# A change to a kernel

A Trainium2 kernel in raw Bass. Each change is traced through the code before it is run; then its result is given, and at the end why.

## The inputs

From the reference program:

~~~python
D_MODEL = 1024
BATCH = 1
SEQ = 512
DEPTH = 1
CHUNK = 64
D_MIX = D_MODEL
D_GMLP = D_MIX // 2
GMLP_GROUPS = 4
GMLP_GROUP_DIM = D_GMLP // GMLP_GROUPS
GMLP_BLOCK = 128
D_SB = D_MIX - D_GMLP
SB_HEADS = 8
SB_HEAD_DIM = D_SB // SB_HEADS
SB_QBLOCK = 128
N_EXPERTS = 64
TOP_K = 8
N_GROUPS = 8
TOPK_GROUPS = 4
D_EXPERT = D_MODEL // 4
D_SHARED = D_EXPERT
ROUTED_SCALE = 2.5
EPS = 1e-6
D_IN = 2 * D_GMLP + 3 * D_SB
kernel_name = 'hybrid_gmlp_stickbreak_moe_block'
_drawn_inputs = setup_inputs
def setup_inputs(seed: int = 0) -> dict:
    key = jax.random.key(seed)
    ks = jax.random.split(key, 24)
    n = lambda k, shape, s: jax.random.normal(k, shape, jnp.float32) * s
    L, D, E, F = DEPTH, D_MODEL, N_EXPERTS, D_EXPERT
    return {
        'x': n(ks[0], (BATCH, SEQ, D), 1.0),
        'c': n(ks[1], (BATCH, D), 1.0),
        'w_ada': n(ks[2], (L, D, 6 * D), 0.5 * D ** -0.5),
        'b_ada': n(ks[3], (L, 6 * D), 0.02),
        'g_pre_mix': 1.0 + n(ks[4], (L, D), 0.02),
        'w_in': n(ks[5], (L, D, D_IN), D ** -0.5),
        'ln_sgu_g': 1.0 + n(ks[6], (L, D_GMLP), 0.02),
        'ln_sgu_b': n(ks[7], (L, D_GMLP), 0.02),
        'w_spatial': n(ks[8], (L, GMLP_GROUPS, GMLP_BLOCK, GMLP_BLOCK), GMLP_BLOCK ** -0.5),
        'b_spatial': 1.0 + n(ks[9], (L, GMLP_GROUPS, GMLP_BLOCK), 0.1),
        'g_branch': 1.0 + n(ks[10], (L, D_MIX), 0.02),
        'w_out': n(ks[11], (L, D_MIX, D), D_MIX ** -0.5),
        'g_post_mix': 1.0 + n(ks[12], (L, D), 0.02),
        'g_pre_ffn': 1.0 + n(ks[13], (L, D), 0.02),
        'w_router': n(ks[14], (L, D, E), D ** -0.5),
        'router_bias': n(ks[15], (L, E), 0.01),
        'w_gate': n(ks[16], (L, E, D, F), D ** -0.5),
        'w_up': n(ks[17], (L, E, D, F), D ** -0.5),
        'w_down': n(ks[18], (L, E, F, D), F ** -0.5),
        'ws_gate': n(ks[19], (L, D, D_SHARED), D ** -0.5),
        'ws_up': n(ks[20], (L, D, D_SHARED), D ** -0.5),
        'ws_down': n(ks[21], (L, D_SHARED, D), D_SHARED ** -0.5),
        'g_post_ffn': 1.0 + n(ks[22], (L, D), 0.02),
    }
def setup_inputs(seed=0):
    import zlib
    import numpy as np
    out = dict(_drawn_inputs(seed))
    spreads = {}
    factors = {'g_pre_mix': 3.143,
     'ln_sgu_g': 6.824,
     'ln_sgu_b': 7.047,
     'g_branch': 4.027,
     'g_post_mix': 3.784,
     'g_post_ffn': 8.0}
    for name, (base, spread) in spreads.items():
        noise = np.random.default_rng([zlib.crc32(name.encode()), seed]).standard_normal(out[name].shape)
        drawn = base * np.exp(spread * noise) if base else spread * noise
        out[name] = __import__('jax').numpy.asarray(drawn.astype(out[name].dtype))
    for name, factor in factors.items():
        out[name] = (out[name] * factor).astype(out[name].dtype)
    return out
~~~

## The kernel

This version passes the check below. Parts that the changes do not touch are left out, as marked.

~~~python
from contextlib import ExitStack
import concourse.bass as bass
from concourse import mybir
F32 = mybir.dt.float32
F32R = mybir.dt.float32r
BF16 = mybir.dt.bfloat16
I32 = mybir.dt.int32
ALU = mybir.AluOpType
ACT = mybir.ActivationFunctionType
AX_X = mybir.AxisListType.X
P = 128
D = 1024
T = 512
TT = T // P
# ... lines 15 to 19 left out
HEADS = 8
HD = 64
CHUNK = 64
E = 64
# ... lines 24 to 32 left out
BANK = 512
# ... lines 34 to 39 left out
def block_kernel(nc, x, c, w_ada, b_ada, g_pre_mix, w_in, ln_sgu_g, ln_sgu_b, w_spatial, b_spatial,
                 g_branch, w_out, g_post_mix, g_pre_ffn, w_router, router_bias, w_gate, w_up,
                 w_down, ws_gate, ws_up, ws_down, g_post_ffn, out):
    with ExitStack() as ctx:
        def sem(name):
            return ctx.enter_context(nc.semaphore(name))
# ... lines 46 to 56 left out
        acc = at("acc", [P, 2, D], F32, 16 * KB)
        grow = at("grow", [P, D], F32, 24 * KB)
# ... lines 59 to 73 left out
        h2t = at("h2t", [P, KD, T], F32, 120 * KB)
        vv = at("vv", [P, TT, 512], F32, 128 * KB)
        wsd = at("wsd", [P, KF, D], F32, 40 * KB)
        ga1 = at("ga1", [P, D], F32, 0)
# ... lines 78 to 99 left out
        scores = at("scores", [P, TT, E], F32, 184 * KB)
# ... lines 101 to 128 left out
        ones = small("ones", [P, P], F32)
# ... lines 130 to 179 left out
        ps = ctx.enter_context(nc.psum_tensor("ps", [P, 8 * BANK], F32))
        def bank(b, n=1):
            return ps[:, b * BANK:(b + n) * BANK]
# ... lines 183 to 189 left out
        row_in = sem("row_in")
        grow_in = sem("grow_in")
        ada_in = [sem(f"ada_in{s}") for s in range(ADA_SLOTS)]
        sh_mm = sem("sh_mm")
        sh_ok = sem("sh_ok")
        ada_used = sem("ada_used")
# ... lines 196 to 218 left out
        row_ok = sem("row_ok")
# ... lines 220 to 233 left out
        og_lo = sem("og_lo")
# ... lines 235 to 254 left out
        h2_tr = sem("h2_tr")
        h2_ev = sem("h2_ev")
# ... lines 257 to 310 left out
        wg_v = w_gate.rearrange("e (p k) f -> e p (k f)", k=KD)
        wu_v = w_up.rearrange("e (p k) f -> e p (k f)", k=KD)
        wd_v = w_down.rearrange("e (p k) n -> e p (k n)", k=KF)
# ... lines 314 to 322 stand in the diff
        COLG = [2 * DG, 2 * DG + 512, 2 * DG + 1024, DG, 0]
        PIECES = 2 * len(COLG)
        H1_BANK = [0, 1, 2, 3, 4, 5, 6, 4]
# ... lines 326 to 331 stand in the diff
        OV = 2 * BANK
        ZOFF = {3: 0, 2: 512, 0: 896, 1: 1024}
        ZW = {t: P * (t + 1) for t in range(TT)}
# ... lines 335 to 344 left out
        def _(sp):
            sp.dma_start(c_col[:, :], c.rearrange("(p k) -> p k", k=KD)).then_inc(c_in, 16)
            for t in range(TT):
                sp.dma_start(xs[:, t, :], x[t * P:(t + 1) * P, :]).then_inc(x_in[t], 16)
            def load_win(i):
                g, h = i // 2, i % 2
                sp.dma_start(wraw[:, i % 2], win_v[:, KH * h:KH * (h + 1), COLG[g]:COLG[g] + 512])\
                  .then_inc(win_first[i], 16)
            for n in range(4 * len(CHUNKS)):
                g, q = ada_piece(n)
# ... lines 355 to 372 stand in the diff
            for j in range(KH):
                sp.dma_start(woraw[:, 2 * j:2 * j + 2, :], wo_v[:, 2 * j:2 * j + 2, :]).then_inc(wo_in[j], 16)
            def load_gate_up(e, s):
                sp.dma_start(raw[:, s, 0, :], wg_v[bass.ds(e, 1)].rearrange("e p f -> p (e f)")).then_inc(wg_in[s], 16)
                sp.dma_start(raw[:, s, 1, :], wu_v[bass.ds(e, 1)].rearrange("e p f -> p (e f)")).then_inc(wu_in[s], 16)
            def load_down(e, s):
                sp.dma_start(rawd[:, s].rearrange("p k n -> p (k n)"), wd_v[bass.ds(e, 1)].rearrange("e p f -> p (e f)"))\
                  .then_inc(wd_in[s], 16)
            for t in range(TT):
                sp.wait_ge(h2_ok, t + 1)
                sp.dma_start(h_rows[t * P:(t + 1) * P, :], h2p[:, t % 2].rearrange("p k q -> p (k q)"))\
# ... lines 384 to 387 left out
            def split_done(b):
                if isinstance(b, int) and b == 0:
                    sp.wait_ge(lo_pool, 2)
                else:
                    sp.wait_ge(lo_dve, b * 2)
            split_done(0)
            load_gate_up(2, 0)
            sp.wait_ge(sdn_mm, TT)
# ... lines 396 to 398 left out
            def refill(i, s, e, e_down):
                split_done(num(*after(i, s, -2)))
                load_gate_up(e, s)
                sp.wait_ge(dn_mm, num(*after(i, s, -3)))
                load_down(e_down, s)
            with sp.Fori(2, E // 2) as i:
                for s in range(SLOTS):
                    refill(i, s, num(i, s), num(i - 1, s))
            sp.wait_ge(over_ok, 1)
            m = sp.value_load(npair[0:1, 0:1], min_val=0, max_val=OVER // 2)
            with sp.If(m > 0):
                with sp.Fori(E // 2, m + E // 2) as i:
                    for s in range(SLOTS):
                        e = sp.value_load(eid[0:1, bass.ds(num(i, s), 1)], min_val=0, max_val=E - 1)
                        e_down = sp.value_load(eid[0:1, bass.ds(num(i - 1, s), 1)], min_val=0, max_val=E - 1)
                        refill(i, s, e, e_down)
            for s in range(SLOTS):
                e_down = sp.value_load(eid[0:1, bass.ds(m * 2 + (E - 2 + s), 1)], min_val=0, max_val=E - 1)
                sp.wait_ge(dn_mm, m * 2 + (E - 3 + s))
                load_down(e_down, s)
            for s in range(SLOTS):
                sp.wait_ge(scattered[s], m * 16 + 16 * (E // 2))
            for t in range(TT):
                for g in range(2):
                    sp.dma_start(yall[:, t, 4 * g:4 * g + 4], y_v[t][:, 4 * g:4 * g + 4]).then_inc(y_in[2 * t + g], 16)
            for t in range(TT):
                for hf in range(2):
                    cols = slice(hf * 512, (hf + 1) * 512)
                    sp.wait_ge(out_ok, 2 * t + hf + 1)
                    sp.dma_start(out[t * P:(t + 1) * P, cols], xs[:, t, cols]).then_inc(out_done, 16)
            sp.wait_ge(out_done, 16 * 2 * TT)
        @block.gpsimd
        def _(gp):
# ... lines 432 to 440 left out
            gp.memset(ones[:, :], 1.0)
# ... lines 442 to 484 left out
            gp.wait_ge(o_mm, HEADS)
# ... lines 486 to 531 left out
            with gp.If(n > 0):
                with gp.Fori(0, n) as j:
                    e = gp.value_load(eid[0:1, bass.ds(j + E, 1)], min_val=0, max_val=E - 1)
                    gp.tensor_tensor(posb[:, :, bass.ds(j + E, 1)].rearrange("p t b -> p (t b)"),
                                     posb[:, :, bass.ds(e, 1)].rearrange("p t b -> p (t b)"),
                                     offs[:, bass.ds(j, 1)].to_broadcast([P, TT]), ALU.add).then_inc(fill_step, 1)
# ... lines 538 to 555 left out
        def _(ac):
            A = nc.scalar.activation
# ... lines 558 to 562 left out
            def load(dst, src):
                ac.dma_start(dst, src).then_inc(vec_in, 16)
            def load_row(dst, src):
                ac.dma_start(dst, src).then_inc(row_in, 16)
# ... lines 567 to 571 left out
            A(sc_col[:, :], c_col[:, :], ACT.Silu).then_inc(sc_ok, 1)
            roots = [0]
            def take_root(st, c0=0, c1=TT):
                roots[0] += 1
                ac.wait_ge(var_ok, roots[0])
                A(root[:, st, c0:c1], var[:, st, c0:c1], ACT.Sqrt).then_inc(root_ok, 1)
            for t in range(TT):
                ac.wait_ge(x_in[t], 16)
                ins = A(junk[:, :], xs[:, t, :], ACT.Square, accum_out=stat[:, ST_X, t:t + 1])
# ... lines 581 to 583 left out
            for t in range(TT):
                A(z1[:, t].rearrange("p k q -> p q k"), xs[:, t, :].rearrange("p (q k) -> p q k", k=KD),
                  ACT.Copy, scale=rs[:, ST_X, t:t + 1]).then_inc(z_ok, 1)
            def piece_high(i):
# ... lines 588 to 593 left out
                A(wphi[:, i % 2], wraw[:, i % 2], ACT.Copy).then_inc(wphi_ok, 1)
            ac.wait_ge(sh_mm, 4)
            A(sh_row[:, :], bank(5, 2)[0:1, :], ACT.Copy).then_inc(sh_ok, 1)
            piece_high(0)
            ac.wait_ge(ab_ok, 1)
            for k in range(KD):
                ac.wait_ge(h1_tr, k + 1)
                if k >= 2:
                    ac.wait_ge(h1_dve, k - 1)
# ... lines 603 to 608 stand in the diff
                    if g == 0:
                        ins = A(qt[:, m, :], src, ACT.Copy, scale=HD ** -0.5)
                    elif g == 1:
                        ins = A(kt[:, m, :], src, ACT.Copy)
                    elif g == 2:
                        ins = A(vv[:, m, :], src, ACT.Copy)
                    else:
                        ins = A(v_sb[:, m, :], src, ACT.Gelu_apprx_tanh, accum_out=stat[:, ST_VS, m:m + 1])
                    ins.then_inc(proj_ev, 1)
            def u_out(n):
                ac.wait_ge(u_mm, n + 1)
                A(u_sb[:, n, :], bank(6 + n % 2), ACT.Gelu_apprx_tanh).then_inc(u_ev, 1)
            def og_out(n):
                if n == 0:
                    ac.wait_ge(rs_g_ok, 1)
                ac.wait_ge(g_mm, n + 1)
                t, hf = n // 2, n % 2
                A(og[:, t, hf * 512:(hf + 1) * 512], bank(6 + n % 2), ACT.Copy, scale=rs[:, ST_G, t:t + 1])\
# ... lines 627 to 632 stand in the diff
                if h >= 1:
                    ac.wait_ge(att_ok, h)
                A(rest[:, :], ps[:, 0:1280], ACT.Sigmoid, scale=-1.0).then_inc(beta_ok, 1)
            def weights_out(h):
# ... lines 637 to 639 left out
                A(at_sb[:, :], ps[:, AT0:AT0 + 1280], ACT.Copy).then_inc(a_ok, 1)
            def pair_out(ct):
                ac.wait_ge(o_mm, 2 * ct + 2)
                if ct >= 2:
                    ac.wait_ge(o_lo, ct)
                A(sq[:, :] if ct else sqacc[:, :], bank(5), ACT.Square)
                A(mixhi[1][:, ct, :], bank(5), ACT.Copy, scale=gb[:, 4 + ct:5 + ct]).then_inc(o_ev, 1)
            def wo_high(j):
                ac.wait_ge(wo_in[j], 16)
                A(wohi[:, 2 * j:2 * j + 2, :], woraw[:, 2 * j:2 * j + 2, :], ACT.Copy).then_inc(wohi_ok, 1)
            def gated_out(k):
                ac.wait_ge(og_tr, k + 1)
                A(mixhi[0][:, k, :], bank(6 + k % 2), ACT.Copy, scale=gb[:, k:k + 1]).then_inc(og_ev, 1)
# ... lines 653 to 655 left out
            ac.wait_ge(ada_used, 4)
            load_row(lng[:, :], ln_sgu_g.partition_broadcast(P))
            load_row(lnb[:, :], ln_sgu_b.partition_broadcast(P))
            load_row(ga1[:, :], b_ada[GA1 * D:(GA1 + 1) * D].partition_broadcast(P))
            load_row(a2[:, :], b_ada[SC2 * D:(SC2 + 1) * D].partition_broadcast(P))
            load_row(b2[:, :], b_ada[SH2 * D:(SH2 + 1) * D].partition_broadcast(P))
            load_row(ga2[:, :], b_ada[GA2 * D:(GA2 + 1) * D].partition_broadcast(P))
            load_row(rb[:, :], router_bias.partition_broadcast(P))
            ac.dma_start(grow[:, :], g_post_mix.partition_broadcast(P)).then_inc(grow_in, 16)
            piece_high(3)
# ... lines 666 to 674 stand in the diff
            sigmoids(0)
            ac.wait_ge(vmean_ok, 1)
            for t in range(TT):
                ins = A(junk_v[:, :], v_sb[:, t, :], ACT.Square, accum_out=stat[:, ST_V, t:t + 1])
# ... lines 679 to 683 left out
            u_out(2)
            weights_out(0)
            u_out(3)
            sigmoids(2)
# ... lines 688 to 693 stand in the diff
            weights_out(2)
            gated_out(2)
            gated_out(3)
            ac.wait_ge(og_ok, GROUPS)
            for t in range(TT):
# ... lines 699 to 717 stand in the diff
                if t >= 1:
                    ac.wait_ge(sact_ok, t)
                A(sg[:, :], bank(SH_BANK[t])[:, 0:F], ACT.Silu).then_inc(ssg_ok, 1)
            def shared_evac(t):
# ... lines 722 to 724 left out
                A(sht[:, t % 2], bank(6)[:, 0:F].rearrange("p (k q) -> p k q", k=KF), ACT.Copy)\
                    .then_inc(sat_ev, 1)
            def shared_rows(t):
                ac.wait_ge(sdn_mm, t + 1)
                A(ysh[t][:, :], bank(4, 2), ACT.Copy).then_inc(sdn_ev, 1)
            def high(i, s, half):
# ... lines 731 to 736 left out
                A(whi[:, s, :, cols], raw[:, s, :, cols], ACT.Copy).then_inc(hi_ok, 1)
            def squares_s(t):
                ac.wait_ge(wo_o, t + 1)
                A(junk_s[:, :], og[:, t, :], ACT.Square, accum_out=stat[:, ST_S, t:t + 1]).then_inc(sumsq, 1)
            def squares_o(t):
                ac.wait_ge(wo_x, t + 1)
                A(junk_o[:, :], xs[:, t, :], ACT.Square, accum_out=stat[:, ST_O, t:t + 1]).then_inc(sumsq, 1)
            def rows_out(t):
                ac.wait_ge(h2_tr, t + 1)
                A(h2t[:, :, t * P:(t + 1) * P], bank(S_BANK[t], 2).rearrange("p (k q) -> p k q", k=KD), ACT.Copy)\
                    .then_inc(h2_ev, 1)
            def silu(i, s):
                ac.wait_ge(gu_mm, num(i, s) + 1)
                A(sg[:, :], bank(GU_BANK[s])[:, 0:F], ACT.Silu).then_inc(silu_ok, 1)
            def ht_high(i, s):
                ac.wait_ge(ht_tr, num(i, s) + 1)
                A(hthi[s][:, :, :], bank(0, 2).rearrange("p (k q) -> p k q", k=KD), ACT.Copy).then_inc(hthi_ok, 1)
            def act_rows(i, s):
                ac.wait_ge(at_tr, num(i, s) + 1)
                A(actt[:, :, :], bank(3)[:, 0:F].rearrange("p (k q) -> p k q", k=KF), ACT.Copy).then_inc(actt_ok, 1)
            def y_out(i, s):
# ... lines 758 to 760 left out
                A(ysb[s][:, :], bank(4, 2), ACT.Copy).then_inc(y_ok, 1)
# ... lines 762 to 775 left out
                squares_o(t)
                if t >= 1:
                    rows_out(t - 1)
            take_root(ST_O, TT - 1, TT)
            shared_silu(0)
            rows_out(TT - 1)
            ac.wait_ge(lg_mm, 1)
            A(scores[:, :, :], ps[:, 2 * BANK:2 * BANK + TT * E].rearrange("p (t e) -> p t e", t=TT),
              ACT.Sigmoid).then_inc(sig_ok, 1)
            shared_evac(0)
            shared_silu(1)
            high(0, 0, 0)
            high(0, 0, 1)
            shared_rows(0)
            shared_evac(1)
# ... lines 791 to 818 left out
            A(root[:, ST_O, 0:1], ones[:, 0:1], ACT.Sqrt).then_inc(root_set, 1)
            ac.wait_ge(root_set, 1)
            for t in range(TT):
                ac.wait_ge(ysum_ok, t + 1)
                A(junk[:, :], yall[:, t, 3, :], ACT.Square, accum_out=stat[:, ST_S, t:t + 1]).then_inc(sumsq, 1)
                take_root(ST_S, t, t + 1)
        @block.tensor
        def _(pe):
            mm = pe.matmul
# ... lines 828 to 834 left out
            def shift_row(n):
                _, q = ada_piece(n)
                pe.wait_ge(ada_in[ADA_SLOT[n]], 16 * ada_count(n))
                for r in range(2):
                    k = 2 * q + r
                    for hf in range(2):
                        ins = mm(bank(5 + hf)[0:1, :], sc_col[:, k:k + 1], ada[ADA_SLOT[n]][:, r, hf * 512:(hf + 1) * 512],
                                 start=(k == 0), stop=(k == KD - 1))
                ins.then_inc(sh_mm, 1)
            pe.wait_ge(sc_ok, 1)
            for n in range(FIRST // 2):
# ... lines 846 to 851 left out
            for k in range(KD):
                ins = mm(ps[:, 7 * BANK + KD + k:7 * BANK + KD + k + 1], shifts[:, k, :], ones[0:1, 0:1],
# ... lines 854 to 856 left out
            cols = acc[:, 0, :].rearrange("p (q k) -> p k q", k=KD)
            for k in range(KD):
                ins = mm(ps[:, 7 * BANK + k:7 * BANK + k + 1], cols[:, k, :], ones[:, 0:1], start=True, stop=True)
            ins.then_inc(mod_mm, 1)
            for k in range(5, KD - 1):
                h1_transposes(k)
            pe.wait_ge(h1_act, H1_BANK[KD - 1] + 1)
# ... lines 864 to 873 stand in the diff
                g, h = i // 2, i % 2
                pe.wait_ge(wplo_dve, i + 1)
                pe.wait_ge(wplo_pool, i + 1)
                if i < 2:
                    pe.wait_ge(h1_dve, KH * (i + 1))
                for m in range(4):
                    if h == 0 and g >= 1:
                        pe.wait_ge(proj_ev, 4 * (g - 1) + m + 1)
                    for k in range(KH):
                        wh, wl = wphi[:, i % 2, k, :], wplo[:, i % 2, k, :]
                        hh, hl = h1hi[:, KH * h + k, :], h1lo[:, KH * h + k, :]
                        for n, (w, x_) in enumerate(((wh, hh), (wl, hh), (wh, hl))):
                            if g < 2:
                                st, mv = w[:, m * P:(m + 1) * P], x_
                            else:
                                st, mv = x_[:, m * P:(m + 1) * P], w
                            ins = mm(bank(m), st, mv, start=(h == 0 and k == 0 and n == 0),
# ... lines 891 to 899 stand in the diff
                    pe.wait_ge(wplo_pool, i + 1)
                    h = i % 2
                    for k in range(KH):
# ... lines 903 to 905 left out
                        for j, (w, x_) in enumerate(((wh, hh), (wl, hh), (wh, hl))):
                            ins = mm(bank(6 + n % 2), x_, w, start=(h == 0 and k == 0 and j == 0),
                                     stop=(h == 1 and k == KH - 1 and j == 2))
                ins.then_inc(u_mm, 1)
            def mix(g):
# ... lines 911 to 916 left out
                mm(bank(6 + g % 2), wspt[:, g, :], v_sb[:, :, g * P:(g + 1) * P], start=True, stop=True)\
                    .then_inc(mixed_mm, 1)
            def gated_tr(k):
                if k < 2:
                    pe.wait_ge(og_ok, 3 + k)
                else:
                    pe.wait_ge(og_lo, k - 1)
                for t in range(TT):
                    ins = transpose(bank(6 + k % 2)[:, t * P:(t + 1) * P], u_sb[:, t, k * P:(k + 1) * P])
                ins.then_inc(og_tr, 1)
# ... lines 927 to 933 stand in the diff
                for k in range(4):
                    for j, (m_, w) in enumerate(((mixhi, wohi), (mixhi, wolo), (mixlo, wohi))):
                        ins = mm(bank(6 + n % 2), m_[0][:, k, t * P:(t + 1) * P], w[:, k, hf * 512:(hf + 1) * 512],
                                 start=(k == 0 and j == 0), stop=(k == 3 and j == 2))
                ins.then_inc(g_mm, 1)
            project(0)
            project(1)
# ... lines 941 to 943 left out
                ins = transpose(bank(4)[:, g * P:(g + 1) * P], wsp[:, g, :])
            ins.then_inc(wsp_tr, 1)
            project(2)
# ... lines 947 to 958 stand in the diff
                    pe.wait_ge(proj_ev, 16)
                else:
                    pe.wait_ge(beta_ok, 2 * h)
                for t in (3, 2, 0, 1):
                    mm(ps[:, ZOFF[t]:ZOFF[t] + ZW[t]], qt[r0:r0 + HD, ct, t * P:(t + 1) * P],
                       kt[r0:r0 + HD, ct, 0:ZW[t]], start=(t != 0), stop=True, skip_group_check=True)
                for t in (3, 2, 0, 1):
                    o = ZOFF[t] + P * t
                    ins = mm(ps[:, o:o + P], identb[:, :], negmask[:, :], start=False, stop=True,
                             skip_group_check=True)
                ins.then_inc(z_mm, 1)
            def weights_tr(h):
                pe.wait_ge(att_ok, h + 1)
                pe.wait_ge(beta_ok, min(2 * h + 4, 2 * HEADS))
                if h >= 1:
                    pe.wait_ge(a_ok, h)
                for t in range(TT):
                    for j in range(t + 1):
                        o = AT0 + AOFF[j] + P * (t - j)
                        i = ZOFF[t] + P * j
                        ins = transpose(ps[:, o:o + P], beta[:, h % 2, i:i + P])
                ins.then_inc(att_tr, 1)
            def values_mm(h):
# ... lines 982 to 985 left out
                for j in range(TT):
                    ins = mm(bank(5)[r0:r0 + HD, j * P:T], vv[:, j, h * HD:(h + 1) * HD],
# ... lines 988 to 990 left out
            def filler(h, part):
                if h < 2:
                    u_chunk(2 * h + part)
                elif h == 2:
                    mix(2 * part)
                    mix(2 * part + 1)
# ... lines 997 to 1013 stand in the diff
                ins = mm(ps[:, 6 * BANK + t:6 * BANK + t + 1], sqacc[:, t * P:(t + 1) * P], ones[:, 0:1],
                         start=True, stop=True)
            ins.then_inc(ss_mm, 1)
            def out_s(t):
# ... lines 1018 to 1022 left out
                for hf in range(2):
                    for k in range(4):
                        for j, (m_, w) in enumerate(((mixhi, wohi), (mixhi, wolo), (mixlo, wohi))):
                            ins = mm(bank(S_BANK[t] + hf), m_[1][:, k, t * P:(t + 1) * P],
                                     w[:, 4 + k, hf * 512:(hf + 1) * 512],
                                     start=(k == 0 and j == 0), stop=(k == 3 and j == 2))
                ins.then_inc(wo_mm, 1)
            def h2_transposes(t):
                pe.wait_ge(h2_ok, t + 1)
                for k in range(KD):
                    ins = transpose(ps[:, S_BANK[t] * BANK + k * P:S_BANK[t] * BANK + (k + 1) * P],
                                    h2p[:, t % 2, k, :])
                ins.then_inc(h2_tr, 1)
            def router(t):
                pe.wait_ge(h2_ev, t + 1)
                for k in range(KD):
                    ins = mm(ps[:, 2 * BANK + t * E:2 * BANK + (t + 1) * E], h2t[:, k, t * P:(t + 1) * P],
                             wr[:, k, :], start=(k == 0), stop=(k == KD - 1))
                if t == TT - 1:
                    ins.then_inc(lg_mm, 1)
            def shared_up(t):
                if t < 2:
                    pe.wait_ge(h2_ev, t + 1)
                for k in range(KD):
                    ins = mm(bank(SH_BANK[t]), h2t[:, k, t * P:(t + 1) * P], wsgu[:, :, k, :],
                             start=(k == 0), stop=(k == KD - 1))
                ins.then_inc(sgu_mm, 1)
# ... lines 1050 to 1058 left out
            def shared_down(t):
# ... lines 1060 to 1062 left out
                for hf in range(2):
                    for k in range(KF):
                        ins = mm(bank(4 + hf), sht[:, t % 2, k, :], wsd[:, k, hf * 512:(hf + 1) * 512],
                                 start=(k == 0), stop=(k == KF - 1))
                ins.then_inc(sdn_mm, 1)
            def positions():
                pe.wait_ge(sel_ok, 1)
                for t in range(TT):
                    for t2 in range(t + 1):
                        ins = mm(ps[:, 7 * BANK + t * E:7 * BANK + (t + 1) * E], (ustrb if t2 == t else onesb)[:, :],
                                 selb[:, t2, :], start=(t2 == 0), stop=(t2 == t))
                ins.then_inc(cnt_mm, 1)
            def tokens():
                for t in range(TT):
                    ins = mm(ps[0:E, OV:OV + 1], selb[:, t, :], onesb[:, 0:1], start=(t == 0), stop=(t == TT - 1))
                ins.then_inc(count_mm, 1)
            def indices(i, s):
                pe.wait_ge(onehot_ok, num(i, s) + 1)
                for t in range(TT):
                    ins = mm(ps[:, 7 * BANK:7 * BANK + VC], s_onehot[:, t, :], vcur[:, t, :],
                             start=(t == 0), stop=(t == TT - 1))
                ins.then_inc(idx_mm, 1)
            def rows_in(i, s):
# ... lines 1086 to 1088 left out
                for k in range(KD):
                    ins = transpose(ps[:, k * P:(k + 1) * P], hg[s][:, k, :])
                ins.then_inc(ht_tr, 1)
            def gate_up(i, s, k0, k1):
                if k0 == 0:
                    pe.wait_ge(htlo_ok, num(i, s) + 1)
                for k in range(k0, k1):
# ... lines 1096 to 1102 left out
                    mm(out_, hthi[s][:, k, :], hi, start=(k == 0), stop=False)
                    mm(out_, hthi[s][:, k, :], lo, start=False, stop=False)
                    ins = mm(out_, htlo[s][:, k, :], hi, start=False, stop=(k == KD - 1))
                if k1 == KD:
                    ins.then_inc(gu_mm, 1)
            def acts_tr(i, s):
                pe.wait_ge(act_ok, num(i, s) + 1)
                for k in range(KF):
                    ins = transpose(ps[:, 3 * BANK + k * P:3 * BANK + (k + 1) * P], act_s[:, k, :])
                ins.then_inc(at_tr, 1)
            def down(i, s):
# ... lines 1114 to 1117 left out
                for hf in range(2):
                    for k in range(KF):
                        ins = mm(bank(4 + hf), actt[:, k, :], rawd[:, s, k, hf * 512:(hf + 1) * 512],
# ... lines 1121 to 1128 left out
                down(*after(i, s, -1))
            for t in range(TT):
                out_s(t)
            h2_transposes(0)
# ... lines 1133 to 1139 stand in the diff
            router(1)
# ... lines 1141 to 1146 stand in the diff
            shared_down(0)
            shared_tr(1)
            positions()
            tokens()
            shared_down(1)
            indices(0, 0)
            shared_up(3)
# ... lines 1154 to 1161 left out
            mm(ps[0:E, OV + 1:OV + 2], ustrb[0:E, 0:E], extb[:, :], start=True, stop=True)
            mm(ps[0:1, OV + 2:OV + 3], extb[:, :], onesb[0:E, 0:1], start=True, stop=True).then_inc(start_mm, 1)
            rows_in(0, 1)
            pe.wait_ge(selx_ok, 1)
            mm(ps[0:1, OV + 64:OV + 64 + OVER], iote[:, :], selx[:, :], start=True, stop=True)
            mm(ps[:, OV + 128:OV + 128 + OVER], ones[0:E, :], jm[:, :], start=True, stop=True).then_inc(over_mm, 1)
# ... lines 1168 to 1181 left out
            def part_sum(t):
# ... lines 1183 to 1186 left out
                for n, rows in enumerate(terms):
# ... lines 1188 to 1191 left out
                    for hf in range(2):
                        ins = mm(bank(b0 + hf), ident[:, :], rows[:, hf * 512:(hf + 1) * 512],
# ... lines 1194 to 1198 left out
        def _(v):
# ... lines 1200 to 1207 left out
            def factor(st, width, c0=0, c1=TT, src=None, wait=True):
# ... lines 1209 to 1212 left out
                V.tensor_scalar(vv_, stat[:, st, c0:c1] if src is None else src, 1.0 / width, EPS,
                                ALU.mult, ALU.add).then_inc(var_ok, 1)
# ... lines 1215 to 1219 left out
                then(V.tensor_scalar(nt[:, c0:c1], nt[:, c0:c1], -0.5, 1.5, ALU.mult, ALU.add))
                then(V.tensor_tensor(r, r, nt[:, c0:c1], ALU.mult))
            v.wait_ge(sc_ok, 1)
            def weigh_piece(n):
                ch, q = ada_piece(n)
                a = 0 if n < FIRST else ch % 2
                if q == 0 and n >= FIRST:
                    v.wait_ge(mod_mm, ch - 1 if ch > 2 else 2)
                v.wait_ge(ada_in[ADA_SLOT[n]], 16 * ada_count(n))
                for r in range(2):
                    k = 2 * q + r
                    src = ada[ADA_SLOT[n]][:, r, :]
                    if k == 0:
                        ins = V.tensor_scalar(acc[:, a, :], src, sc_col[:, 0:1], None, ALU.mult)
                    else:
                        ins = V.scalar_tensor_tensor(out=acc[:, a, :], in0=src, scalar=sc_col[:, k:k + 1],
                                                     in1=acc[:, a, :], op0=ALU.mult, op1=ALU.add)
                    if r == 0:
                        then(ins)
                    else:
                        ins.then_inc(ada_used, 1)
                        v.wait_ge(ada_used, q + 1 if n < FIRST else n - 3)
# ... lines 1242 to 1247 left out
            def gated_low(k):
                v.wait_ge(og_ev, k + 1)
                low_out(0, k, bank(6 + k % 2)).then_inc(og_lo, 1)
            factor(ST_X, D)
            v.sem_inc(rs_x_ok, 1)
            for n in range(FIRST // 2, FIRST):
# ... lines 1254 to 1257 left out
            m = ps[:, 7 * BANK:7 * BANK + 2 * KD]
            then(V.scalar_tensor_tensor(out=a1c[:, :], in0=m[:, 0:KD], scalar=1.0, in1=bsc[:, :],
                                        op0=ALU.add, op1=ALU.add))
            then(V.tensor_tensor(a1c[:, :], a1c[:, :], gpm[:, :], ALU.mult))
            V.tensor_tensor(b1c[:, :], m[:, KD:2 * KD], bsh[:, :], ALU.add).then_inc(ab_ok, 1)
            v.wait_ge(ab_ok, 1)
            def piece_low(i):
                v.wait_ge(wphi_ok, i + 1)
                V.tensor_tensor(wplo[:, i % 2, 0:KH // 2], wraw[:, i % 2, 0:KH // 2],
                                wphi[:, i % 2, 0:KH // 2].bitcast(F32), ALU.subtract).then_inc(wplo_dve, 1)
            for k in range(KD):
                v.wait_ge(h1_act, k + 1)
                then(V.tensor_copy(h1hi[:, k, :], h1f[:, k % 2]))
                V.tensor_tensor(h1lo[:, k, :], h1f[:, k % 2], h1hi[:, k, :].bitcast(F32), ALU.subtract)\
                    .then_inc(h1_dve, 1)
                if k == KH - 1:
                    piece_low(0)
# ... lines 1275 to 1284 stand in the diff
                    ins = V.tensor_tensor(dst[:, :], dst[:, :], grow[:, :], ALU.mult)
                ins.then_inc(row_ok, 1)
            def gate(g):
                v.wait_ge(mixed_mm, g + 1)
                V.scalar_tensor_tensor(out=u_sb[:, :, g * P:(g + 1) * P],
                                       in0=bank(6 + g % 2).rearrange("p (t q) -> p t q", t=TT),
                                       scalar=bsp[:, g:g + 1], in1=u_sb[:, :, g * P:(g + 1) * P],
                                       op0=ALU.add, op1=ALU.mult).then_inc(og_ok, 1)
            def v_norm():
                factor(ST_V, DG)
                for t in range(TT):
# ... lines 1296 to 1298 left out
                    ins = V.tensor_tensor(v_sb[:, t, :], v_sb[:, t, :], lnb[:, :], ALU.add)
                    ins.then_inc(vn_ok, 1) if t == TT - 1 else then(ins)
            def attend(h):
                v.wait_ge(beta_ok, 2 * h + 2)
                then(V.tensor_tensor_scan(rest[:, ::-1], rest[:, ::-1], restart[:, ::-1], 1.0, ALU.mult, ALU.max))
                V.tensor_tensor(beta[:, h % 2, 0:1279], beta[:, h % 2, 0:1279], rest[:, 1:1280], ALU.mult)\
                    .then_inc(att_ok, 1)
            def pair_low(ct):
                v.wait_ge(o_ev, ct + 1)
                if ct >= 1:
                    then(V.tensor_tensor(sqacc[:, :], sqacc[:, :], sq[:, :], ALU.add))
                low_out(1, ct, bank(5)).then_inc(o_lo, 1)
            def weigh(*pieces):
# ... lines 1312 to 1340 stand in the diff
                ins = V.tensor_scalar(v_sb[:, t, :], v_sb[:, t, :], nt[:, t:t + 1], None, ALU.add)
            ins.then_inc(vmean_ok, 1)
            v.wait_ge(restart_ok, 1)
            attend(0)
            v_norm()
            attend(1)
            v.wait_ge(u_ev, TT)
            gate(0)
            gate(1)
# ... lines 1350 to 1355 stand in the diff
            gated_low(2)
# ... lines 1357 to 1367 stand in the diff
            v.sem_inc(rs_sb_ok, 1)
            def project_out(t):
                v.wait_ge(wo_mm, t + 1)
                v.wait_ge(g_ev, 2 * t + 2)
                o = og[:, t, :]
                V.scalar_tensor_tensor(out=o, in0=bank(S_BANK[t], 2), scalar=rs[:, ST_X, t:t + 1], in1=o,
                                       op0=ALU.mult, op1=ALU.add).then_inc(wo_o, 1)
                v.wait_ge(wo_o, t + 1)
            def residual(t):
                o = otmp[:, t % 2, :]
                then(V.tensor_tensor(o, og[:, t, :], ga1[:, :], ALU.mult))
                factor(ST_S, D, t, t + 1)
                V.scalar_tensor_tensor(out=xs[:, t, :], in0=o, scalar=rs[:, ST_S, t:t + 1], in1=xs[:, t, :],
                                       op0=ALU.mult, op1=ALU.add).then_inc(wo_x, 1)
                v.wait_ge(wo_x, t + 1)
                then(V.tensor_tensor(o, xs[:, t, :], a2[:, :], ALU.mult))
            def second_norm(t):
# ... lines 1385 to 1388 left out
                V.scalar_tensor_tensor(out=h2p[:, t % 2].rearrange("p k q -> p q k"),
# ... lines 1390 to 1392 left out
                                       op0=ALU.mult, op1=ALU.add).then_inc(h2_ok, 1)
# ... lines 1394 to 1408 left out
            then(V.tensor_tensor(biased[:, :, :], scores[:, :, :],
                                 rb[:, :].unsqueeze(1).to_broadcast([P, TT, E]), ALU.add))
# ... lines 1411 to 1414 left out
            then(V.tensor_tensor(gs[:, :, :], top2[:, :, :, 0], top2[:, :, :, 1], ALU.add))
# ... lines 1416 to 1426 left out
            then(V.tensor_tensor(gcmp[:, :, :, :], gcmp[:, :, :, :], gcmp2[:, :, :, :], ALU.add))
            then(V.tensor_reduce(gm[:, :, :], gcmp[:, :, :, :], AX_X, ALU.add))
# ... lines 1429 to 1433 left out
            then(V.tensor_scalar(gm[:, :, :], gm[:, :, :], -NEG, NEG, ALU.mult, ALU.add))
            then(V.tensor_tensor(masked[:, :, :].rearrange("p t (g e) -> p t g e", g=EG),
                                 masked[:, :, :].rearrange("p t (g e) -> p t g e", g=EG), gmb, ALU.add))
# ... lines 1437 to 1444 left out
            then(V.tensor_tensor(gates[:, :, 0:E], scores[:, :, :], sel[:, :, :], ALU.mult))
            then(V.tensor_reduce(wsum[:, :], gates[:, :, 0:E], AX_X, ALU.add))
# ... lines 1447 to 1451 left out
            for t in range(TT):
                ins = V.tensor_tensor_scan(rank[:, t, :], ones[:, 0:E], sel[:, t, :], 0.0, ALU.mult, ALU.add)
# ... lines 1454 to 1462 left out
            then(V.scalar_tensor_tensor(out=posm[:, :, :],
                                        in0=ps[:, 7 * BANK:7 * BANK + TT * E].rearrange("p (t e) -> p t e", t=TT),
                                        scalar=1.0, in1=sel[:, :, :], op0=ALU.add, op1=ALU.mult))
            then(V.tensor_scalar(posb[:, :, 0:E], posm[:, :, :], -1.0, None, ALU.add))
            def over_count():
                v.wait_ge(count_mm, 1)
                cnt = ps[0:E, OV:OV + 1]
                then(V.tensor_scalar(ext[:, 0:1], cnt, 128.5, None, ALU.is_gt))
                for lim in (256.5, 384.5):
                    then(V.scalar_tensor_tensor(out=ext[:, 0:1], in0=cnt, scalar=lim, in1=ext[:, 0:1],
                                                op0=ALU.is_gt, op1=ALU.add))
                V.tensor_copy(extb[:, :], ext[:, 0:1]).then_inc(ext_ok, 1)
            def over_select():
                v.wait_ge(start_mm, 1)
                then(V.tensor_copy(ext[:, 1:2], ps[0:E, OV + 1:OV + 2]))
                then(V.tensor_copy(nover[:, :], ps[0:1, OV + 2:OV + 3]))
                then(V.tensor_scalar(npair[:, :], nover[:, :], 1.0, None, ALU.add))
# ... lines 1480 to 1484 left out
                then(V.scalar_tensor_tensor(out=jm[:, :], in0=tmp32[:, :], scalar=1.0, in1=selx[:, :],
                                            op0=ALU.add, op1=ALU.mult))
                V.tensor_scalar(jm[:, :], jm[:, :], -float(P), None, ALU.mult).then_inc(selx_ok, 1)
            def over_tables():
                v.wait_ge(over_mm, 1)
                V.tensor_copy(offs[:, :], ps[:, OV + 128:OV + 128 + OVER])
                V.tensor_copy(eid[:, E:E + OVER], ps[0:1, OV + 64:OV + 64 + OVER]).then_inc(over_ok, 1)
# ... lines 1492 to 1504 left out
            def tables(i, s):
# ... lines 1506 to 1510 left out
                V.tensor_reduce(both, ps[:, 7 * BANK:7 * BANK + VC].rearrange("p (a c) -> p a c", a=2),
                                AX_X, ALU.add).then_inc(slotv_ok, 1)
                v.wait_ge(slotv_ok, b + 1)
                V.tensor_scalar(col(destr, b), both[:, 0:1], -1.0, float(NO_ROW), ALU.mult, ALU.add)\
# ... lines 1515 to 1578 left out
            def add_rows(t):
# ... lines 1580 to 1582 left out
                for r in Y_DVE:
                    then(V.tensor_tensor(y, y, yall[:, t, r, :], ALU.add))
                v.wait_ge(ypart_mm, t + 1)
                V.tensor_tensor(y, y, bank(Y_BANK[t], 2), ALU.add).then_inc(ysum_ok, 1)
                v.wait_ge(ysum_ok, t + 1)
                then(V.tensor_tensor(yall[:, t, 0, :], y, ga2[:, :], ALU.mult))
            def rows_done(t):
                factor(ST_S, D, t, t + 1)
                for hf in range(2):
                    cols = slice(hf * 512, (hf + 1) * 512)
                    V.scalar_tensor_tensor(out=xs[:, t, cols], in0=yall[:, t, 0, cols], scalar=rs[:, ST_S, t:t + 1],
                                           in1=xs[:, t, cols], op0=ALU.mult, op1=ALU.add).then_inc(out_ok, 1)
# ... lines 1595 to 1597 left out
_INS = ['x', 'c', 'w_ada', 'b_ada', 'g_pre_mix', 'w_in', 'ln_sgu_g', 'ln_sgu_b', 'w_spatial', 'b_spatial',
        'g_branch', 'w_out', 'g_post_mix', 'g_pre_ffn', 'w_router', 'router_bias', 'w_gate', 'w_up',
        'w_down', 'ws_gate', 'ws_up', 'ws_down', 'g_post_ffn']
# ... lines 1601 to 1617 left out
~~~

## The check

Each version is built for the chip and then run in the instruction-level simulator with its race detector on. The run must end, and the outputs must be finite and agree with the reference within bounds. A version can fail by a data race, a semaphore race, a deadlock, NaN or inf, wrong values, a read of memory that it has not written, or a refusal by the build. The simulator fills memory that was never written with NaN and refuses most reads of bytes that still belong to an earlier tile.

## Change 1, to the kernel above

~~~diff
--- before.py
+++ after.py
@@ -314,9 +314,11 @@
         y_v = y_rows.rearrange("(t p r) n -> t p r n", r=TOPK, p=P)
         SC1, SH1, GA1, SC2, SH2, GA2 = 1, 0, 2, 4, 3, 5
         FIRST = 8
-        ADA_SLOT = [0, 1, 2, 3, 4, 5, 0, 1] + [6 + n % 2 for n in range(FIRST, 24)]
+        ADA_SLOT = [0, 1, 2, 3, 4, 5, 0, 1, 2, 3, 4, 5, 1, 6, 7, 2, 1, 6, 7, 2, 1, 6, 7, 1]
         def ada_piece(n):
             return n // 4, n % 4
+        def ada_last(n):
+            return max(i for i in range(n) if ADA_SLOT[i] == ADA_SLOT[n])
         def ada_count(n):
             return ADA_SLOT[:n + 1].count(ADA_SLOT[n])
         CHUNKS = [SH1, SC1, GA1, SC2, SH2, GA2]
@@ -326,6 +328,8 @@
         S_BANK = [0, 2, 4, 6]
         SH_BANK = [1, 3, 1, 3]
         AT0 = 1280
+        MOD_BANK = {2: 6, 3: 6, 4: 6, 5: 3}
+        FILL = {4: ((0,), (1,)), 5: ((2,), (3,)), 6: ((), (4,)), 7: ((), (5,)), 8: ((6,), ())}
         GU_BANK = [6, 2]
         Y_BANK = [0, 2, 6, 0]
         Y_PE, Y_DVE = (0, 1, 2, 4), (5, 6, 7)
@@ -355,18 +359,14 @@
                 if n == FIRST:
                     load_win(0)
                     load_win(1)
-                if n in (6, 7):
-                    sp.wait_ge(sh_mm, n - 5)
-                elif n == FIRST:
+                if ADA_SLOT[n] >= 6 and n < 15:
                     sp.wait_ge(h1_tr, KD)
-                elif n >= FIRST + 2:
-                    sp.wait_ge(ada_used, n - 5)
-                if n == 16:
-                    sp.wait_ge(row_ok, 1)
-                    sp.dma_start(grow[:, :], g_pre_ffn.partition_broadcast(P)).then_inc(grow_in, 16)
-                if n == 21:
-                    sp.wait_ge(row_ok, 2)
-                    sp.dma_start(grow[:, :], g_post_ffn.partition_broadcast(P)).then_inc(grow_in, 16)
+                elif n >= 6:
+                    m = ada_last(n)
+                    if m < FIRST // 2:
+                        sp.wait_ge(sh_mm, m + 1)
+                    else:
+                        sp.wait_ge(ada_used, m - 3)
                 sp.dma_start(ada[ADA_SLOT[n]][:, :, :], ada_v[:, 2 * q:2 * q + 2, CHUNKS[g] * D:(CHUNKS[g] + 1) * D])\
                   .then_inc(ada_in[ADA_SLOT[n]], 16)
             sp.wait_ge(u_mm, TT)
@@ -603,6 +603,7 @@
                 A(h1f[:, k % 2], bank(H1_BANK[k]), ACT.Identity, bias=b1c[:, k:k + 1], scale=a1c[:, k:k + 1])\
                     .then_inc(h1_act, 1)
             def evacuate(g):
+                ac.wait_ge(ada_used, (6, 7, 8, 16)[g])
                 for m in range(4):
                     ac.wait_ge(proj_mm, 8 * g + 4 + m + 1)
                     src = bank(m)
@@ -627,6 +628,8 @@
                     .then_inc(g_ev, 1)
             def sigmoids(h):
                 ac.wait_ge(z_mm, h + 1)
+                if h == 0:
+                    ac.wait_ge(ada_used, 19)
                 if h >= 2:
                     ac.wait_ge(att_tr, h - 1)
                 A(beta[:, h % 2], ps[:, 0:1280], ACT.Sigmoid).then_inc(beta_ok, 1)
@@ -666,9 +669,13 @@
             piece_high(4)
             evacuate(1)
             piece_high(5)
+            ac.wait_ge(row_ok, 1)
+            ac.dma_start(grow[:, :], g_pre_ffn.partition_broadcast(P)).then_inc(grow_in, 16)
             piece_high(6)
             evacuate(2)
             piece_high(7)
+            ac.wait_ge(row_ok, 2)
+            ac.dma_start(grow[:, :], g_post_ffn.partition_broadcast(P)).then_inc(grow_in, 16)
             piece_high(8)
             evacuate(3)
             piece_high(9)
@@ -688,6 +695,7 @@
             weights_out(1)
             wo_high(0)
             wo_high(1)
+            pair_out(0)
             sigmoids(3)
             gated_out(0)
             gated_out(1)
@@ -699,19 +707,21 @@
                 ins = A(junk_v[:, :], u_sb[:, t, :], ACT.Square, accum_out=stat[:, ST_G, t:t + 1])
                 ins.then_inc(sumsq, 1) if t == TT - 1 else then(ins)
             take_root(ST_G)
-            pair_out(0)
             for h in range(4, HEADS):
-                n = 2 * (h - 4)
+                if h % 2 == 1:
+                    pair_out((h - 3) // 2)
                 sigmoids(h)
-                og_out(n)
+                for n in FILL[h][0]:
+                    og_out(n)
                 weights_out(h - 1)
-                og_out(n + 1)
+                for n in FILL[h][1]:
+                    og_out(n)
                 if h < 6:
                     wo_high(h - 2)
-                if h % 2 == 1:
-                    pair_out((h - 3) // 2)
             weights_out(HEADS - 1)
+            og_out(6)
             pair_out(3)
+            og_out(7)
             take_root(ST_X)
             def shared_silu(t):
                 ac.wait_ge(sgu_mm, t + 1)
@@ -864,10 +874,10 @@
             h1_transposes(KD - 1)
             def modulation_row(ch):
                 pe.wait_ge(acc_ok, ch)
-                if ch > 2:
+                if 2 < ch < 5:
                     pe.wait_ge(row_ok, ch - 2)
                 for hf in range(2):
-                    ins = mm(bank(6 + hf), ones[:, :], acc[:, ch % 2, hf * 512:(hf + 1) * 512],
+                    ins = mm(bank(MOD_BANK[ch] + hf), ones[:, :], acc[:, ch % 2, hf * 512:(hf + 1) * 512],
                              start=True, stop=True)
                 ins.then_inc(mod_mm, 1)
             def project(i):
@@ -891,9 +901,9 @@
                                      stop=(h == 1 and k == KH - 1 and n == 2))
                     ins.then_inc(proj_mm, 1)
             def u_chunk(n):
-                if n < 2:
-                    pe.wait_ge(row_ok, 4)
-                else:
+                if n == 0:
+                    pe.wait_ge(row_ok, 3)
+                elif n >= 2:
                     pe.wait_ge(u_ev, n - 1)
                 for i in (8, 9):
                     pe.wait_ge(wplo_dve, i + 1)
@@ -927,7 +937,7 @@
             def out_g(n):
                 t, hf = n // 2, n % 2
                 if n < 2:
-                    pe.wait_ge(og_lo, 3 + n)
+                    pe.wait_ge(og_lo, 4)
                     pe.wait_ge(wolo_ok, 2)
                 else:
                     pe.wait_ge(g_ev, n - 1)
@@ -947,12 +957,11 @@
             project(3)
             modulation_row(2)
             project(4)
+            project(5)
             modulation_row(3)
-            project(5)
             project(6)
             modulation_row(4)
             project(7)
-            modulation_row(5)
             def scores_mm(h):
                 r0, ct = HD * (h % 2), h // 2
                 if h == 0:
@@ -997,17 +1006,25 @@
                 elif h == 3:
                     gated_tr(2 * part)
                     gated_tr(2 * part + 1)
-                elif h < HEADS:
-                    out_g(2 * (h - 4) + part)
+                else:
+                    for n in FILL[h][part]:
+                        out_g(n)
             for h in range(HEADS + 1):
                 if h < HEADS:
                     scores_mm(h)
-                filler(h, 0)
+                    filler(h, 0)
+                if h == 0:
+                    modulation_row(5)
+                elif h == 1:
+                    pe.wait_ge(row_ok, 4)
                 if h >= 1:
                     weights_tr(h - 1)
+                if h == HEADS:
+                    filler(h, 0)
                 filler(h, 1)
                 if h >= 1:
                     values_mm(h - 1)
+            out_g(2 * TT - 1)
             pe.wait_ge(o_lo, 4)
             pe.wait_ge(g_ev, 2 * TT - 1)
             for t in range(TT):
@@ -1133,7 +1150,6 @@
             pe.wait_ge(wsgu_in, 32)
             shared_up(0)
             h2_transposes(1)
-            shared_up(1)
             pe.wait_ge(wr_in, 16)
             router(0)
             h2_transposes(2)
@@ -1141,6 +1157,7 @@
             h2_transposes(3)
             router(2)
             router(3)
+            shared_up(1)
             shared_tr(0)
             shared_up(2)
             pe.wait_ge(wsd_in, 16)
@@ -1275,10 +1292,10 @@
             def mod_row(ch, dst, gain, plus_one):
                 v.wait_ge(mod_mm, ch + 1)
                 if plus_one:
-                    ins = V.scalar_tensor_tensor(out=dst[:, :], in0=bank(6, 2), scalar=1.0, in1=dst[:, :],
+                    ins = V.scalar_tensor_tensor(out=dst[:, :], in0=bank(MOD_BANK[ch], 2), scalar=1.0, in1=dst[:, :],
                                                  op0=ALU.add, op1=ALU.add)
                 else:
-                    ins = V.tensor_tensor(dst[:, :], bank(6, 2), dst[:, :], ALU.add)
+                    ins = V.tensor_tensor(dst[:, :], bank(MOD_BANK[ch], 2), dst[:, :], ALU.add)
                 if gain:
                     then(ins)
                     v.wait_ge(grow_in, 16 * gain)
@@ -1312,29 +1329,30 @@
                 for n in pieces:
                     weigh_piece(n)
             piece_low(1)
+            weigh(8, 9)
             piece_low(2)
-            weigh(8, 9, 10)
+            weigh(10, 11)
             v.wait_ge(wsp_tr, 1)
             then(V.tensor_copy(wspt[:, :, :], bank(4).rearrange("p (g q) -> p g q", g=GROUPS)))
             V.memset(wspt[CHUNK:P, :, 0:CHUNK], 0.0).then_inc(wsp_ok, 1)
             piece_low(3)
-            weigh(11, 12, 13)
+            weigh(12, 13)
+            v.wait_ge(row_in, 16 * 7)
+            mod_row(2, ga1, 1, False)
             piece_low(4)
             weigh(14, 15)
-            v.wait_ge(row_in, 16 * 7)
-            mod_row(2, ga1, 1, False)
             piece_low(5)
             weigh(16, 17)
             mod_row(3, a2, 2, True)
+            piece_low(6)
             weigh(18, 19)
-            piece_low(6)
+            piece_low(7)
             weigh(20, 21)
-            piece_low(7)
-            weigh(22, 23)
             mod_row(4, b2, 0, False)
             piece_low(8)
+            weigh(22, 23)
+            piece_low(9)
             mod_row(5, ga2, 3, False)
-            piece_low(9)
             v.wait_ge(proj_ev, 16)
             then(V.tensor_scalar(nt[:, :], stat[:, ST_VS, :], -1.0 / DG, None, ALU.mult))
             for t in range(TT):
@@ -1350,6 +1368,7 @@
             attend(2)
             gate(2)
             gate(3)
+            pair_low(0)
             gated_low(0)
             gated_low(1)
             attend(3)
@@ -1357,11 +1376,10 @@
             gated_low(3)
             factor(ST_G, DG)
             v.sem_inc(rs_g_ok, 1)
-            pair_low(0)
             for h in range(4, HEADS):
-                attend(h)
                 if h % 2 == 1:
                     pair_low((h - 3) // 2)
+                attend(h)
             pair_low(3)
             v.wait_ge(ss_mm, 1)
             factor(ST_X, DG, src=ps[:, 6 * BANK:6 * BANK + TT], wait=False)
~~~

### Trace

1. Hunks in order, no judgement.
   - `ADA_SLOT` and `ada_last`: slots 0-7 of the `ada` buffers are rotated differently.
   - `MOD_BANK`, `FILL`: modulation row 5 goes to PSUM banks 3-4; the `out_g`/`og_out` order is tabled.
   - SP loop: new waits on `sh_mm`, `ada_used`, `h1_tr`; the two `grow` loads leave.
   - `evacuate`: a wait on `ada_used` 6/7/8/16. `sigmoids(0)`: `ada_used` 19.
   - ACT: the `grow` loads arrive after `row_ok` 1 and 2; `pair_out` and `og_out` move.
   - PE: `modulation_row`, `u_chunk`, `out_g` waits; projection order; `filler`; last `out_g`.
   - PE tail: `shared_up(1)` moves from before `router(0)` to after `router(3)`. Banks 1-3, `h2_ev`.
   - DVE: `mod_row` bank, piece order, `pair_low` order.

2. Slot table. It has 24 entries, matching `range(4 * len(CHUNKS))`. Piece n ≥ 4 finishes at `ada_used` n-3. Trips: n=6, last 0, `sh_mm` 1; n=9, last 3, `sh_mm` 4; n=10, last 4, `ada_used` 1; n=12, last 7, `ada_used` 4; n=13 and 14, `h1_tr` 8; n=15, last 8, `ada_used` 5; n=16, last 12, 9; n=23, last 20, 17. Each wait names the previous reader of the slot. `ada_count` follows the same list, so reader counts agree. This closes at `m = ada_last(n)`.

3. Overlays of `ada`. The evacuation waits are piece 9 (slot 3), piece 10 (slot 4), piece 11 (slot 5) and piece 19 (slot 2), each the last use of that slot. `sigmoids(0)` waits for piece 22, the last of slot 7. Slot 1 ends at piece 23; `u_chunk(0)` needs `wplo_dve` 10, and `piece_low(9)` follows `weigh(22, 23)`, so `u_out` is later. Addresses of the slots are left out; nothing further is claimed.

4. Could the early phase deadlock? `evacuate(0)` needs pieces 8 and 9, which DVE does before `piece_low(2)`; they need SP loads and `mod_mm` 2 only. ACT then needs `row_ok` 1 after `piece_high(5)`: DVE reaches `mod_row(2)` after `piece_low(3)` and pieces 12 and 13, and PE issues `modulation_row(2)` after `project(3)`. `row_ok` 2 after `piece_high(7)`: `mod_row(3)` needs `mod_mm` 4, issued after `project(5)`, with `grow_in` 32 from the load just issued. `evacuate(3)` needs piece 19, done after `piece_low(6)`. `mod_row(5)` needs PE through `u_chunk(0)`, which needs `wplo_dve` 10 and `row_ok` 3, both earlier on DVE. No cycle.

5. Does `modulation_row(5)` hit live PSUM? Banks 3-4 are written after `scores_mm(0)`, whose `proj_ev` 16 frees bank 3. Bank 4 held the spatial weights, copied by DVE before `piece_low(3)`; `u_chunk(0)` already waited for `piece_low(9)`. Scores occupy columns 0-1279, banks 0 to 2. The next writer of banks 3-4 is `weights_tr(0)`, behind `pe.wait_ge(row_ok, 4)`. That closes it. Banks 6-7 for `u_chunk(0)` and `u_chunk(1)` are free at `row_ok` 3.

6. Accumulator pair. Channel 4 waits `mod_mm` 3, channel 5 waits `mod_mm` 4; rows 2 and 3 have then finished reading `acc[0]` and `acc[1]`. Fine.

7. Attention pipeline. `out_g` order on PE is 0,1 (h=4), 2,3 (h=5), 4 (h=6), 5 (h=7), 6 and 7 (after h=8 transposes, and at the end). The ACT order of `og_out` is the same. h=5: `pair_out(1)` needs `o_mm` 4 from `values_mm(3)`, which needs `a_ok` 4, already issued by `weights_out(3)`. h=7: `pair_out(2)` needs `o_mm` 6 and `o_lo` 2; DVE did `pair_low(1)` before `attend(5)`. End: `out_g(7)` waits `g_ev` 6, given by `og_out(5)`. `pair_out(0)` needs `values_mm(1)`, which follows `mix(3)`; `gate(1)` feeding it does not wait for ACT's later work. No cycle in printed lines; the waits inside `values_mm`, and where `sqacc` and `junk_v` lie, are left out.

8. `og_out(7)` now follows `pair_out(3)`, so `o_lo` 4 no longer implies bank 7 is read. `out_s(3)` writes banks 6-7, and its waits, lines 1018 to 1022, are left out. Undecided; no weight is placed on it.

9. The PE tail. New order: `shared_up(0)`, `h2_transposes(1)`, `pe.wait_ge(wr_in, 16)`, `router(0)`, `h2_transposes(2)`, `router(1)`. What separates `h2_transposes(1)` from `router(0)`?
   - `h2_transposes(1)` writes `ps[:, S_BANK[t] * BANK + k * P ...]` with `S_BANK[1]` = 2: columns 1024-2047, banks 2 and 3, then `h2_tr` becomes 2.
   - ACT `rows_out(1)` waits `h2_tr` 2 and reads `bank(2, 2)`, the same columns, then `h2_ev` becomes 2.
   - `router(0)` writes `ps[:, 2 * BANK + t * E : ...]` with t=0: columns 1024-1087, `start=True` at k=0. Its only wait is `pe.wait_ge(h2_ev, t + 1)`, that is 1.

10. Is `h2_ev` 1 enough? It is the evacuation of token tile 0 from banks 0-1, and says nothing about banks 2-3. In the earlier order `shared_up(1)` stood between, with `if t < 2: pe.wait_ge(h2_ev, t + 1)`, i.e. `h2_ev` 2; that wait also protected bank 2 for `router(0)`. The move takes it past `router(3)`. `wr_in` is the router weights' load and orders nothing with ACT. `h2_transposes(1)` itself waits only `h2_ok` 2. So nothing orders the PE write of columns 1024-1087 after the ACT read of them.

11. Consequence. `rows_out(1)` can start only at `h2_tr` 2, the moment PE is also free to enter `router(0)`. The Trainium skill's PSUM page says a TensorE write and a ScalarE read on one bank and quadrant at once is a collision that is not arbitrated. Besides the collision, the first 64 token columns of chunk k=0 of tile 1 can be replaced by logits before ACT copies them into `h2t`. Conversely the later routers are safe: `router(1)` waits `h2_ev` 2.

12. The rest of the tail: `shared_up(1)` writes bank 3 after `h2_ev` 4, with bank 3 read by then. `h2_transposes(2)` and `(3)` use banks 4-7. No fault there.

13. Ranking: the unordered bank 2 pair is present on every schedule and is an overlap of the same bytes, so the race detector should meet it first. Wrong values would only be its consequence. The early slot and grow reshuffle holds in the printed lines. The forecast is a data race between `router(0)` on PE and `rows_out(1)` on ACT.

Verdict before the run: it fails with a data race (chance of passing: 4 in 100).

### Result

The version failed with a data race.

~~~text
PsumBankConflict: PSUM bank conflict (core 0): Activation READ(ps) and the earlier PE WRITE(ps) both use PSUM bank 2, partitions 0-31, and nothing orders them: the earlier instruction is PE instruction #980 and engine Activation is only synchronized with PE instructions through #972.
Prior Instruction I-2597 :  PE Matmult out=[dt.float32@ps_set+1024:[[4096, 128], [1, 64]]] in=[dt.float32@wr_155_set+448:[[512, 128], [1, 64]], dt.float32@h2t_83_set+3584:[[4096, 128], [1, 128]]] start_tensor_calc=False stop_tensor_calc=True tile_size=(128, 128) tile_position=(0, 0) 
Current Instruction I-1165 : ACT Activation wait:S[h2_tr]>=2 out=[dt.float32@h2t_83_set+128:[[4096, 128], [512, 8], [1, 128]]] in=[dt.float32@ps_set+1024:[[4096, 128], [1, 1024]], 0, 1, 0] func=ActivationFunctionType.Copy  update:S[h2_ev]++1
~~~

## Trying a fix

Steps 9 and 10 found this fault. I-2597 is `router(0)` writing `ps` at 1024 (bank 2); I-1165 is `rows_out(1)`, waiting `h2_tr` 2 and reading 1024 columns there. The repair makes `router(0)` wait for `h2_ev` 2, while `shared_up(1)` stays after `router(3)`.

~~~diff
--- before.py
+++ after.py
@@ -1052,5 +1052,5 @@
                 ins.then_inc(h2_tr, 1)
             def router(t):
-                pe.wait_ge(h2_ev, t + 1)
+                pe.wait_ge(h2_ev, max(t + 1, 2))
                 for k in range(KD):
                     ins = mm(ps[:, 2 * BANK + t * E:2 * BANK + (t + 1) * E], h2t[:, k, t * P:(t + 1) * P],
~~~

`router(0)` now starts only after `rows_out(1)` has read banks 2 and 3; the other three routers keep their counts. No cycle is added, since the earlier order waited for `h2_ev` 2 at `shared_up(1)` in the same place. The run had already passed `out_s(3)` without a report on bank 7. The remaining risk is a fault further on, in the left-out waits of the shared expert part, which seems small. Chance of passing: 90 in 100.

The patched version passed the check.

The run bears out that one raised count orders the pair, and the check found no second fault behind it; the patched version was not run on a chip. The patch cures the fault. What follows `router(0)` on the PE queue, `h2_transposes(2)` first, is now also held until `h2_ev` 2, as it was before change 1. It gives up the overlap of `router(0)` with `rows_out(1)`, and keeps the new place of `shared_up(1)`. A wait on `h2_ev` 2 just before the call `router(0)` would do the same.

## Why change 1 failed

The rule that decides the case is that accesses by two engines to one PSUM bank and quadrant need an order. It comes from the Trainium skill's PSUM page. Before the change that order came from the wait inside `shared_up(1)`, which stood ahead of `router(0)`. On a chip an overlap of the two would raise `PSUM_COLLISION`, by that page (not run).

The trace in hindsight. The forecast was right. Steps 9 and 10 decided it, and they hold.

Step 7 left the waits inside `values_mm` and some buffer places open, step 3 the addresses of the `ada` slots, and step 8 the waits of `out_s`. The patched version keeps all those lines and passed, so the simulator found no fault there; for a chip this remains not run.

To carry over. When a matmul block is moved later on the PE queue, check whether a wait inside it also protected memory that the blocks it stood ahead of touch, such as the PSUM bank that one of them writes. Compare each such block's own wait count with the evacuation of the bank it writes, not only with that of its input.
